# Reordered Mamba pair pipeline: head-pair output deferred at group starts, first pair's decay work queued behind a conv, and higher priority for the input-projection weight split

A Trainium2 kernel in Tile, reviewed for correctness before it was run.

## The reference

~~~python
import math
import jax, jax.numpy as jnp
from jax import lax
import numpy as np
D_MODEL = 1024
BATCH = 1
SEQ = 512
DEPTH = 2
N_A_LAYERS = DEPTH // 2
N_B_LAYERS = DEPTH - N_A_LAYERS
SSM_EXPAND = 2
SSM_D_INNER = SSM_EXPAND * D_MODEL
SSM_HEAD_DIM = 64
SSM_HEADS = SSM_D_INNER // SSM_HEAD_DIM
SSM_GROUPS = 4
SSM_HEADS_PER_GROUP = SSM_HEADS // SSM_GROUPS
SSM_STATE = 128
SSM_CONV = 4
SSM_CHUNK = 128
SSM_CONV_DIM = SSM_D_INNER + 2 * SSM_GROUPS * SSM_STATE
SSM_IN_DIM = 2 * SSM_D_INNER + 2 * SSM_GROUPS * SSM_STATE + SSM_HEADS
SB_HEADS = 16
SB_HEAD_DIM = 64
SB_WIDTH = SB_HEADS * SB_HEAD_DIM
SB_BLOCK = 128
D_FF = 2816
FFN_CONV = 3
PLE_DIM = 256
NORM_EPS = 1e-6
SSM_NORM_EPS = 1e-5
kernel_name = "yoco_mamba2_stickbreak_hybrid"
def rms_norm(x, gain, eps=NORM_EPS):
    xf = x.astype(jnp.float32)
    y = xf * lax.rsqrt(jnp.mean(xf * xf, axis=-1, keepdims=True) + eps)
    return (y * gain.astype(jnp.float32)).astype(x.dtype)
def causal_depthwise_conv(u, w, b):
    k = w.shape[0]
    out = lax.conv_general_dilated(
        u, w[:, None, :].astype(u.dtype), window_strides=(1,), padding=[(k - 1, 0)],
        dimension_numbers=("NWC", "WIO", "NWC"), feature_group_count=u.shape[-1])
    return out + b.astype(u.dtype)
def ssd_chunked(x, dt, a, b_mat, c_mat):
    bsz, seq = x.shape[0], x.shape[1]
    nc, L = seq // SSM_CHUNK, SSM_CHUNK
    G, R, P, N = SSM_GROUPS, SSM_HEADS_PER_GROUP, SSM_HEAD_DIM, SSM_STATE
    xr = (x * dt[..., None]).reshape(bsz, nc, L, G, R, P)
    br = b_mat.reshape(bsz, nc, L, G, N)
    cr = c_mat.reshape(bsz, nc, L, G, N)
    a_dt = (dt * a).reshape(bsz, nc, L, G, R).transpose(0, 1, 3, 4, 2)
    a_cs = jnp.cumsum(a_dt, axis=-1)
    tri = jnp.tril(jnp.ones((L, L), dtype=bool))
    decay_in = jnp.exp(jnp.where(tri, a_cs[..., :, None] - a_cs[..., None, :], -jnp.inf))
    cb = jnp.einsum("bclgn,bcsgn->bcgls", cr, br)
    y_diag = jnp.einsum("bcgls,bcgrls,bcsgrp->bclgrp", cb, decay_in, xr)
    decay_states = jnp.exp(a_cs[..., -1:] - a_cs)
    states = jnp.einsum("bclgn,bcgrl,bclgrp->bcgrpn", br, decay_states, xr)
    states = jnp.concatenate([jnp.zeros_like(states[:, :1]), states], axis=1)
    chunk_sum = jnp.pad(a_cs[..., -1].transpose(0, 2, 3, 1), ((0, 0), (0, 0), (0, 0), (1, 0)))
    chunk_cs = jnp.cumsum(chunk_sum, axis=-1)
    tri_c = jnp.tril(jnp.ones((nc + 1, nc + 1), dtype=bool))
    decay_chunk = jnp.exp(jnp.where(tri_c, chunk_cs[..., :, None] - chunk_cs[..., None, :], -jnp.inf))
    new_states = jnp.einsum("bgrzc,bcgrpn->bzgrpn", decay_chunk, states)
    prev_states = new_states[:, :-1]
    y_off = jnp.einsum("bclgn,bcgrpn,bcgrl->bclgrp", cr, prev_states, jnp.exp(a_cs))
    return (y_diag + y_off).reshape(bsz, seq, SSM_HEADS, P)
def mamba2_mixer(h, in_proj, conv_w, conv_b, dt_bias, a_log, d_skip, norm_w, out_proj):
    bsz, seq, _ = h.shape
    zxbcdt = h @ in_proj
    z = zxbcdt[..., :SSM_D_INNER]
    xbc = zxbcdt[..., SSM_D_INNER:SSM_D_INNER + SSM_CONV_DIM]
    dt_raw = zxbcdt[..., SSM_D_INNER + SSM_CONV_DIM:]
    xbc = jax.nn.silu(causal_depthwise_conv(xbc, conv_w, conv_b)).astype(jnp.float32)
    xs = xbc[..., :SSM_D_INNER].reshape(bsz, seq, SSM_HEADS, SSM_HEAD_DIM)
    bm = xbc[..., SSM_D_INNER:SSM_D_INNER + SSM_GROUPS * SSM_STATE].reshape(bsz, seq, SSM_GROUPS, SSM_STATE)
    cm = xbc[..., SSM_D_INNER + SSM_GROUPS * SSM_STATE:].reshape(bsz, seq, SSM_GROUPS, SSM_STATE)
    dt = jax.nn.softplus(dt_raw.astype(jnp.float32) + dt_bias.astype(jnp.float32))
    a = -jnp.exp(a_log.astype(jnp.float32))
    y = ssd_chunked(xs, dt, a, bm, cm) + xs * d_skip.astype(jnp.float32)[:, None]
    g = (y.reshape(bsz, seq, SSM_D_INNER) * jax.nn.silu(z.astype(jnp.float32))).reshape(bsz, seq, SSM_GROUPS, -1)
    g = g * lax.rsqrt(jnp.mean(g * g, axis=-1, keepdims=True) + SSM_NORM_EPS)
    g = g.reshape(bsz, seq, SSM_D_INNER) * norm_w.astype(jnp.float32)
    return g.astype(h.dtype) @ out_proj
def stick_breaking_attention(q, k, v):
    seq = q.shape[1]
    scale = SB_HEAD_DIM ** -0.5
    outs = []
    for blk in range(seq // SB_BLOCK):
        q0 = blk * SB_BLOCK
        q1 = q0 + SB_BLOCK
        z = jnp.einsum("bthd,bshd->bhts", q[:, q0:q1], k[:, :q1]).astype(jnp.float32) * scale
        causal = (q0 + jnp.arange(SB_BLOCK))[:, None] > jnp.arange(q1)[None, :]
        log_beta = jax.nn.log_sigmoid(z)
        log_keep = jnp.where(causal, jax.nn.log_sigmoid(-z), 0.0)
        log_rest = lax.cumsum(log_keep, axis=3, reverse=True) - log_keep
        w = jnp.where(causal, jnp.exp(log_beta + log_rest), 0.0)
        outs.append(jnp.einsum("bhts,bshd->bthd", w.astype(v.dtype), v[:, :q1]))
    return jnp.concatenate(outs, axis=1)
def conv_glu_ffn(h, w_up, conv_w, conv_b, w_down):
    u = causal_depthwise_conv(h @ w_up, conv_w, conv_b)
    gate, val = jnp.split(u, 2, axis=-1)
    return (jax.nn.silu(gate) * val) @ w_down
def per_layer_embedding(h, p_i, norm_gain, w_gate, w_proj):
    gate = jax.nn.sigmoid(rms_norm(h, norm_gain) @ w_gate)
    return gate * (p_i @ w_proj)
def setup_inputs(seed: int = 0) -> dict:
    key = jax.random.key(seed)
    ks = iter(jax.random.split(key, 32))
    def normal(shape, scale):
        return scale * jax.random.normal(next(ks), shape, jnp.float32)
    def gain(shape):
        return 1.0 + normal(shape, 0.02)
    x = normal((BATCH, SEQ, D_MODEL), 1.0)
    p = normal((DEPTH, BATCH, SEQ, PLE_DIM), 1.0)
    attn_norm = gain((DEPTH, D_MODEL))
    ffn_norm = gain((DEPTH, D_MODEL))
    ple_norm = gain((DEPTH, D_MODEL))
    ssm_in_proj = normal((N_A_LAYERS, D_MODEL, SSM_IN_DIM), D_MODEL ** -0.5)
    ssm_conv_w = normal((N_A_LAYERS, SSM_CONV, SSM_CONV_DIM), SSM_CONV ** -0.5)
    ssm_conv_b = normal((N_A_LAYERS, SSM_CONV_DIM), 0.01)
    u = jax.random.uniform(next(ks), (N_A_LAYERS, SSM_HEADS), jnp.float32)
    dt0 = jnp.exp(u * (math.log(0.1) - math.log(0.001)) + math.log(0.001))
    ssm_dt_bias = dt0 + jnp.log(-jnp.expm1(-dt0))
    ssm_a_log = jnp.log(jax.random.uniform(next(ks), (N_A_LAYERS, SSM_HEADS), jnp.float32, 1.0, 16.0))
    ssm_d = 1.0 + normal((N_A_LAYERS, SSM_HEADS), 0.1)
    ssm_norm = gain((N_A_LAYERS, SSM_D_INNER))
    ssm_out_proj = normal((N_A_LAYERS, SSM_D_INNER, D_MODEL), SSM_D_INNER ** -0.5)
    kv_norm = gain((D_MODEL,))
    w_kv = normal((D_MODEL, 2 * SB_WIDTH), D_MODEL ** -0.5)
    w_q = normal((N_B_LAYERS, D_MODEL, SB_WIDTH), D_MODEL ** -0.5)
    w_o = normal((N_B_LAYERS, SB_WIDTH, D_MODEL), SB_WIDTH ** -0.5)
    ffn_up = normal((DEPTH, D_MODEL, 2 * D_FF), D_MODEL ** -0.5)
    ffn_conv_w = normal((DEPTH, FFN_CONV, 2 * D_FF), FFN_CONV ** -0.5)
    ffn_conv_b = normal((DEPTH, 2 * D_FF), 0.01)
    ffn_down = normal((DEPTH, D_FF, D_MODEL), D_FF ** -0.5)
    ple_gate = normal((DEPTH, D_MODEL, D_MODEL), D_MODEL ** -0.5)
    ple_proj = normal((DEPTH, PLE_DIM, D_MODEL), PLE_DIM ** -0.5)
    final_norm = gain((D_MODEL,))
    return {"x": x, "p": p, "attn_norm": attn_norm, "ffn_norm": ffn_norm, "ple_norm": ple_norm,
            "ssm_in_proj": ssm_in_proj, "ssm_conv_w": ssm_conv_w, "ssm_conv_b": ssm_conv_b,
            "ssm_dt_bias": ssm_dt_bias, "ssm_a_log": ssm_a_log, "ssm_d": ssm_d,
            "ssm_norm": ssm_norm, "ssm_out_proj": ssm_out_proj, "kv_norm": kv_norm, "w_kv": w_kv,
            "w_q": w_q, "w_o": w_o, "ffn_up": ffn_up, "ffn_conv_w": ffn_conv_w,
            "ffn_conv_b": ffn_conv_b, "ffn_down": ffn_down, "ple_gate": ple_gate,
            "ple_proj": ple_proj, "final_norm": final_norm}
def reference(x, p, attn_norm, ffn_norm, ple_norm, ssm_in_proj, ssm_conv_w, ssm_conv_b,
              ssm_dt_bias, ssm_a_log, ssm_d, ssm_norm, ssm_out_proj, kv_norm, w_kv,
              w_q, w_o, ffn_up, ffn_conv_w, ffn_conv_b, ffn_down, ple_gate, ple_proj,
              final_norm):
    bsz, seq, _ = x.shape
    h = x
    k_shared = None
    v_shared = None
    for i in range(DEPTH):
        hn = rms_norm(h, attn_norm[i])
        if i < N_A_LAYERS:
            mix = mamba2_mixer(hn, ssm_in_proj[i], ssm_conv_w[i], ssm_conv_b[i], ssm_dt_bias[i],
                               ssm_a_log[i], ssm_d[i], ssm_norm[i], ssm_out_proj[i])
        else:
            j = i - N_A_LAYERS
            q = (hn @ w_q[j]).reshape(bsz, seq, SB_HEADS, SB_HEAD_DIM)
            o = stick_breaking_attention(q, k_shared, v_shared)
            mix = o.reshape(bsz, seq, SB_WIDTH) @ w_o[j]
        h = h + mix
        h = h + conv_glu_ffn(rms_norm(h, ffn_norm[i]), ffn_up[i], ffn_conv_w[i], ffn_conv_b[i], ffn_down[i])
        h = h + per_layer_embedding(h, p[i], ple_norm[i], ple_gate[i], ple_proj[i])
        if i == N_A_LAYERS - 1:
            kv = rms_norm(h, kv_norm) @ w_kv
            k_shared = kv[..., :SB_WIDTH].reshape(bsz, seq, SB_HEADS, SB_HEAD_DIM)
            v_shared = kv[..., SB_WIDTH:].reshape(bsz, seq, SB_HEADS, SB_HEAD_DIM)
    return rms_norm(h, final_norm)
_drawn_inputs = setup_inputs
def setup_inputs(seed=0):
    import zlib
    import numpy as np
    out = dict(_drawn_inputs(seed))
    spreads = {}
    factors = {'ffn_norm': 4.099,
     'ple_norm': 64.0,
     'ssm_conv_b': 4.947,
     'ssm_norm': 3.84,
     'kv_norm': 21.193,
     'ffn_conv_b': 8.0,
     'final_norm': 8.49}
    for name, (base, spread) in spreads.items():
        noise = np.random.default_rng([zlib.crc32(name.encode()), seed]).standard_normal(out[name].shape)
        drawn = base * np.exp(spread * noise) if base else spread * noise
        out[name] = __import__('jax').numpy.asarray(drawn.astype(out[name].dtype))
    for name, factor in factors.items():
        out[name] = (out[name] * factor).astype(out[name].dtype)
    return out
~~~

## The kernel before

This version passed the check below.

~~~python
from contextlib import ExitStack, nullcontext
from functools import partial
import numpy as np
import concourse.bass as bass
import concourse.tile as tile
from concourse import mybir
from concourse._compat import with_exitstack
F32 = mybir.dt.float32
F32R = mybir.dt.float32r
AF = mybir.ActivationFunctionType
ALU = mybir.AluOpType
P = 128
T = 512
NCH = 4
KD = 8
NG = 4
NHEAD = 32
PRI = 60
MASKED = -(2.0 ** 100)
def _plan():
    def full(name, kt, ms):
        return [(name, k, m) for m in ms for k in range(kt)]
    o = full("in", 8, list(range(32, 40)) + [16, 17, 18, 19, 20])
    for q in range(11):
        o += full("in", 8, [q, 21 + q])
    o += full("in", 8, range(11, 16))
    o += [("out", k, m) for m in range(3) for k in range(8)]
    o += [("out", k, m) for m in range(3) for k in range(8, 12)] + full("out", 12, [3])
    o += [("out", k, m) for m in range(4) for k in range(12, 16)]
    o += full("out", 16, range(4, 8))
    for i in "01":
        o += full("up" + i, 8, [f for j in range(22) for f in (j, 22 + j)])
        o += full("dn" + i, 22, range(8))
        o += full("pp" + i, 2, range(8))
        o += full("pg" + i, 8, range(8))
        if i == "0":
            o += full("q", 8, [0]) + full("k", 8, [0]) + full("v", 8, [0])
            o += full("q", 8, [1])
            for p in range(8):
                if p < 7:
                    o += full("k", 8, [p + 1]) + full("v", 8, [p + 1])
                if p < 6:
                    o += full("q", 8, [p + 2])
            o += full("o", 6, range(3)) + [("o", 6, m) for m in range(3)] + full("o", 7, [3, 4, 5])
            o += [("o", 7, m) for m in range(6)] + full("o", 8, [6, 7])
    assert len(o) % 8 == 0
    return o
PLAN = _plan()
NUNIT = len(PLAN) // 8
PRM = {}
_o = 0
for _n, _w in (
    ("fn0", 8), ("pn0", 8), ("an1", 8), ("fn1", 8), ("pn1", 8), ("kvn", 8), ("fin", 8),
    ("scw", 96), ("scb", 24), ("fcw0", 132), ("fcb0", 44), ("fcw1", 132), ("fcb1", 44),
    ("snw", 16), ("dsk", 16), ("dtb", 32), ("alog", 32),
):
    PRM[_n] = (_o, _o + _w)
    _o += _w
NPRM = _o
class Weights:
    def __init__(self, nc, pool, src, ahead=2):
        self.nc, self.pool, self.src, self.ahead = nc, pool, src, ahead
        self.units, self.made, self.pos, self.gains = {}, 0, 0, {}
    def make(self, u, between=None):
        nc = self.nc
        raw = self.pool.tile([P, 8, P], F32, tag="raw", name="raw", bufs=3)
        cuts = 2 if u < 1 else 1
        parts = [slice(c * 8 // cuts, (c + 1) * 8 // cuts) for c in range(cuts)]
        for c, part in enumerate(parts):
            nc.sync.dma_start(
                out=raw[:, part].rearrange("p k m -> p (k m)"),
                in_=self.src[u][:, c * KD * P // cuts:(c + 1) * KD * P // cuts],
            )
            if between:
                between()
        name = PLAN[8 * u][0]
        if name in self.gains:
            nc.gpsimd.tensor_tensor(
                out=raw, in0=raw, in1=self.gains[name].unsqueeze(2).to_broadcast([P, 8, P]), op=ALU.mult
            )
        hi = self.pool.tile([P, 8, P], F32R, tag="whi", name="whi", bufs=3)
        lo = self.pool.tile([P, 8, P], F32R, tag="wlo", name="wlo", bufs=3)
        for c, part in enumerate(parts):
            e = nc.gpsimd if u == 0 and c else nc.vector
            nc.scalar.copy(out=hi[:, part], in_=raw[:, part])
            e.tensor_tensor(out=lo[:, part], in0=raw[:, part], in1=hi[:, part].bitcast(F32), op=ALU.subtract)
        self.units[u] = (hi, lo)
    def next(self, what):
        assert PLAN[self.pos] == what, (PLAN[self.pos], what)
        u, i = divmod(self.pos, 8)
        while self.made < min(NUNIT, u + 1 + self.ahead):
            self.make(self.made)
            self.made += 1
        self.pos += 1
        hi, lo = self.units[u]
        return hi[:, i], lo[:, i]
@with_exitstack
def tile_yoco(ctx: ExitStack, tc: tile.TileContext, xT, pT, prm, cst, csb, wdt, wts, out, dbg=None):
    nc = tc.nc
    V, G, A, PE = nc.vector, nc.gpsimd, nc.scalar, nc.tensor
    const = ctx.enter_context(tc.tile_pool(name="const", bufs=1))
    wp = ctx.enter_context(tc.tile_pool(name="wp", bufs=3))
    sb = ctx.enter_context(tc.tile_pool(name="sb", bufs=1))
    dram = ctx.enter_context(tc.tile_pool(name="dram", bufs=1, space=bass.MemoryType.DRAM))
    ps = ctx.enter_context(tc.tile_pool(name="ps", bufs=1, space=bass.MemoryType.PSUM))
    ctx.enter_context(tc.manual_schedule(engines={mybir.EngineType.PE}))
    def H(dt=F32, shape=(P, T), name="h"):
        return sb.tile(list(shape), dt, tag="H", name=name, bufs=44)
    def S(tag, bufs, dt=F32, name=None):
        return sb.tile([P, T], dt, tag=tag, name=name or tag, bufs=bufs)
    def acc_bank(name="acc"):
        return ps.tile([P, T], F32, tag="acc", name=name, bufs=3)
    def aux_bank(name="aux"):
        return ps.tile([P, T], F32, tag="aux", name=name, bufs=5)
    wg = const.tile([P, KD + KD * NHEAD], F32, name="wg")
    nc.sync.dma_start(out=wg, in_=wdt)
    ga, wd = wg[:, 0:KD], wg[:, KD:].rearrange("p (k m) -> p k m", k=KD)
    wdr = const.tile([P, KD, 2 * NHEAD], F32R, name="wdr")
    A.copy(out=wdr[:, :, 0:NHEAD], in_=wd)
    V.tensor_tensor(
        out=wdr[:, :, NHEAD:], in0=wd, in1=wdr[:, :, 0:NHEAD].bitcast(F32), op=ALU.subtract
    )
    xt, xl = [], iter(range(KD))
    def load_x():
        for _ in range(KD // 2):
            x_k = sb.tile([P, T], F32, tag="X", name="x_k", bufs=8)
            nc.sync.dma_start(out=x_k, in_=xT[:, next(xl)])
            xt.append(x_k)
    wt = Weights(nc, wp, wts)
    wt.make(0, load_x)
    wt.made = 1
    pm = const.tile([P, NPRM], F32, name="pm")
    ct = const.tile([P, 288], F32, name="ct")
    ident, tri, id2 = ct[:, 0:128], ct[:, 128:256], ct[:, 256:288]
    onesr = const.tile([P, P], F32R, name="onesr")
    ones = onesr.bitcast(F32)
    mhalf = const.tile([P, 4], F32, name="mhalf")
    G.memset(mhalf, -0.5)
    def par(n):
        return pm[:, PRM[n][0]:PRM[n][1]]
    hi_act = [None]
    def split(src, gain=None, hi_eng="a", lo_eng="v", hi=None, lo=None):
        hi = hi or H(F32R, name="hi")
        lo = lo or H(F32R, name="lo")
        if gain is None:
            (A.copy if hi_eng == "a" else V.tensor_copy)(out=hi, in_=src)
            (V if lo_eng == "v" else G).tensor_tensor(out=lo, in0=src, in1=hi.bitcast(F32), op=ALU.subtract)
        else:
            if hi_eng == "a":
                hi_act[0] = A.activation(out=hi, in_=src, func=AF.Identity, scale=gain)
            else:
                V.tensor_scalar(out=hi, in0=src, scalar1=gain, scalar2=None, op0=ALU.mult)
            V.scalar_tensor_tensor(
                out=lo, in0=src, scalar=gain, in1=hi.bitcast(F32), op0=ALU.mult, op1=ALU.subtract
            )
        return hi, lo
    def product(acc, name, m, ks, rhs, start=True, stop=True, hooks=None):
        ks = list(ks)
        for n, k in enumerate(ks):
            if hooks and n in hooks:
                hooks[n]()
            wh, wl = wt.next((name, k, m))
            xh, xl = rhs[k]
            PE.matmul(acc, lhsT=wl, rhs=xh, start=start and n == 0, stop=False)
            PE.matmul(acc, lhsT=wh, rhs=xl, start=False, stop=False)
            PE.matmul(acc, lhsT=wh, rhs=xh, start=False, stop=stop and n == len(ks) - 1)
    class Norm:
        def __init__(self, n, eps, kt, late=False):
            self.n, self.eps, self.kt, self.k, self.r = n, eps, kt, 0, None
            self.late, self.acc = late, S("acc_sq", 1)
        def add(self, src, cuts=1):
            last = self.k == self.kt - 1
            t = self.acc if self.k == 0 else S("sq", 2)
            for c in range(cuts):
                cs = slice(c * T // cuts, (c + 1) * T // cuts)
                A.activation(out=t[:, cs], in_=src[:, cs], func=AF.Square)
            self.sq = t
            if self.k and not (last and self.late):
                G.tensor_tensor(out=self.acc, in0=self.acc, in1=t, op=ALU.add)
            self.k += 1
        def sums(self):
            pt = aux_bank("nsum")
            for n, a in enumerate([self.acc, self.sq] if self.late else [self.acc]):
                for c in range(NCH):
                    PE.matmul(
                        pt[:, c:c + 1], lhsT=a[:, c * P:(c + 1) * P], rhs=ones[:, 0:1],
                        start=n == 0 and c == 0, stop=n == int(self.late) and c == NCH - 1, skip_group_check=True,
                    )
            with tc.high_priority(offset=100):
                self.scales(pt)
        def scales(self, pt):
            ms = const.tile([P, NCH], F32, tag="ms", name="ms", bufs=2)
            V.tensor_scalar(
                out=ms, in0=pt[:, 0:NCH], scalar1=1.0 / self.n, scalar2=self.eps, op0=ALU.mult, op1=ALU.add
            )
            G.tensor_tensor(out=ms, in0=ms, in1=mhalf, op=ALU.pow)
            cut = [slice(c * P, (c + 1) * P) for c in range(NCH)]
            if self.late:
                self.dg = [S("dg", 2)]
                for c, cs in enumerate(cut):
                    if c % 2:
                        A.activation(out=self.dg[0][:, cs], in_=ident, func=AF.Identity, scale=ms[:, c:c + 1])
                    else:
                        V.tensor_scalar(
                            out=self.dg[0][:, cs], in0=ident, scalar1=ms[:, c:c + 1], scalar2=None, op0=ALU.mult
                        )
                return
            hi, lo = self.dg = S("dg", 2, F32R), S("dg", 2, F32R)
            for c, cs in enumerate(cut):
                V.tensor_scalar(out=hi[:, cs], in0=ident, scalar1=ms[:, c:c + 1], scalar2=None, op0=ALU.mult)
                V.scalar_tensor_tensor(
                    out=lo[:, cs], in0=ident, scalar=ms[:, c:c + 1], in1=hi[:, cs].bitcast(F32),
                    op0=ALU.mult, op1=ALU.subtract,
                )
        def spread(self):
            self.pr = aux_bank("nspr")
            for n, a in enumerate(self.dg):
                PE.matmul(
                    self.pr, lhsT=ones if self.late else onesr, rhs=a, start=n == 0, stop=n == len(self.dg) - 1
                )
            self.r = S("r", 2)
            A.copy(out=self.r, in_=self.pr)
    def residual(k, acc, norm, gain):
        V.tensor_tensor(out=xt[k], in0=acc, in1=xt[k], op=ALU.add)
        r = split(xt[k], gain)
        norm.add(xt[k])
        return r
    LO = [slice(0, 64), slice(64, 128)]
    n0 = Norm(1024, 1e-6, KD)
    xg = []
    for k in range(KD):
        xg.append(split(xt[k], ga[:, k:k + 1], hi_eng="va"[k % 2]))
    last_hi = hi_act[0]
    dt_ps = aux_bank()
    b0 = acc_bank()
    for k in range(KD):
        for i in range(2):
            PE.matmul(
                dt_ps[0:64], lhsT=wdr[:, k], rhs=xg[k][i], start=k == 0 and i == 0, stop=k == KD - 1 and i == 1,
            )
        product(b0, "in", 32, [k], xg, start=k == 0, stop=k == KD - 1)
    for k in range(KD):
        with tc.issue_after(last_hi.ins) if k > 2 else nullcontext():
            n0.add(xt[k])
    nc.sync.dma_start(out=ct, in_=cst)
    nc.sync.dma_start(out=pm, in_=prm)
    V.tensor_scalar(out=onesr, in0=ident, scalar1=0.0, scalar2=1.0, op0=ALU.mult, op1=ALU.add)
    for a in (par("scw"), par("scb")):
        V.tensor_scalar(out=a, in0=a, scalar1=0.5, scalar2=None, op0=ALU.mult)
    for i in "01":
        cw = par("fcw" + i).rearrange("p (j two k) -> p j two k", two=2, k=3)[:, :, 0]
        cb = par("fcb" + i).rearrange("p (j two) -> p j two", two=2)[:, :, 0]
        V.tensor_scalar(out=cw, in0=cw, scalar1=0.5, scalar2=None, op0=ALU.mult)
        V.tensor_scalar(out=cb, in0=cb, scalar1=0.5, scalar2=None, op0=ALU.mult)
    def conv(acc, r, w, b, taps, f):
        t = S("t", 2)
        V.tensor_tensor(out=t, in0=acc, in1=r, op=ALU.mult)
        c = S("c", 3)
        A.activation(
            out=c, in_=t, func=AF.Identity, scale=w[:, f * taps + taps - 1:f * taps + taps], bias=b[:, f:f + 1]
        )
        for s in range(1, taps):
            i = f * taps + taps - 1 - s
            V.scalar_tensor_tensor(
                out=c[:, s:], in0=t[:, :T - s], scalar=w[:, i:i + 1], in1=c[:, s:], op0=ALU.mult, op1=ALU.add
            )
        return c
    def xbc_ps(f, hooks=None):
        acc = acc_bank()
        product(acc, "in", 16 + f, range(KD), xg, hooks=hooks)
        return acc
    def xbc(f, acc=None):
        acc = acc or xbc_ps(f)
        with tc.high_priority(offset=PRI):
            return silu_conv(f, acc)
    def silu_conv(f, acc):
        c = conv(acc, n0.r, par("scw"), par("scb"), 4, f)
        th = S("th", 1)
        A.activation(out=th, in_=c, func=AF.Tanh)
        o = H(name="xbc") if f < 16 else sb.tile([P, T], F32, tag="X", name="bc", bufs=8)
        V.scalar_tensor_tensor(out=o, in0=th, scalar=1.0, in1=c, op0=ALU.add, op1=ALU.mult)
        return o
    b1 = xbc_ps(17)
    b2 = xbc_ps(18, hooks={0: n0.sums, 6: n0.spread})
    dtr = S("e", 3, name="dtr")
    with tc.high_priority(offset=200):
        V.tensor_tensor(out=dtr[0:64], in0=dt_ps[0:64], in1=n0.r[0:64], op=ALU.mult)
    bT = [xbc(16, b0), xbc(17, b1), xbc(18, b2)]
    tok = H(shape=(P, 4, P), name="tok")
    dt, acs, dst, esum = (tok[:, i] for i in range(4))
    tmp = S("d", 6, name="tmp").rearrange("p (i m) -> p i m", m=P)
    xd, u, sx, q_ = (tmp[:, i] for i in range(4))
    tm2 = S("d", 6, name="tm2").rearrange("p (i m) -> p i m", m=P)
    s2, mx, ea, adt = (tm2[:, i] for i in range(4))
    def dt_part1():
        pt = aux_bank()
        for c in range(NCH):
            PE.matmul(
                pt[:, c * 32:(c + 1) * 32], lhsT=dtr[0:64, c * P:(c + 1) * P], rhs=id2[0:64], start=True, stop=True
            )
        with tc.high_priority(offset=400):
            dt_chain(pt)
    def dt_chain(pt):
        V.tensor_tensor(
            out=xd.rearrange("p (c h) -> p c h", c=NCH), in0=pt[:, 0:P].rearrange("p (c h) -> p c h", c=NCH),
            in1=par("dtb").unsqueeze(1).to_broadcast([P, NCH, NHEAD]), op=ALU.add,
        )
        V.tensor_scalar(out=mx, in0=xd, scalar1=0.0, scalar2=None, op0=ALU.max)
        V.scalar_tensor_tensor(out=u, in0=mx, scalar=-2.0, in1=xd, op0=ALU.mult, op1=ALU.add)
        A.activation(out=u, in_=u, func=AF.Exp)
        V.tensor_scalar(out=sx, in0=u, scalar1=2.0, scalar2=None, op0=ALU.add)
        V.reciprocal(out=sx, in_=sx)
        V.tensor_tensor(out=sx, in0=sx, in1=u, op=ALU.mult)
        V.tensor_tensor(out=s2, in0=sx, in1=sx, op=ALU.mult)
        V.tensor_scalar(out=q_, in0=s2, scalar1=1.0 / 15, scalar2=None, op0=ALU.mult)
        for k in (13, 11, 9, 7, 5, 3):
            V.scalar_tensor_tensor(out=q_, in0=q_, scalar=1.0 / k, in1=s2, op0=ALU.add, op1=ALU.mult)
        V.scalar_tensor_tensor(out=q_, in0=q_, scalar=1.0, in1=sx, op0=ALU.add, op1=ALU.mult)
        V.scalar_tensor_tensor(out=dt, in0=q_, scalar=2.0, in1=mx, op0=ALU.mult, op1=ALU.add)
        A.activation(out=ea[:, 0:NHEAD], in_=par("alog"), func=AF.Exp)
        V.scalar_tensor_tensor(
            out=adt.rearrange("p (c h) -> p c h", c=NCH), in0=dt.rearrange("p (c h) -> p c h", c=NCH), scalar=-1.0,
            in1=ea[:, 0:NHEAD].unsqueeze(1).to_broadcast([P, NCH, NHEAD]), op0=ALU.mult, op1=ALU.mult,
        )
    def dt_part2():
        pa = aux_bank()
        PE.matmul(pa[:, 0:P], lhsT=tri, rhs=adt, start=True, stop=True)
        PE.matmul(pa[:, P:2 * P], lhsT=ones, rhs=adt, start=True, stop=True)
        V.tensor_copy(out=acs, in_=pa[:, 0:P])
        V.tensor_tensor(out=dst, in0=pa[:, P:2 * P], in1=acs, op=ALU.subtract)
        A.activation(out=dst, in_=dst, func=AF.Exp)
        A.activation(out=esum, in_=pa[:, P:2 * P], func=AF.Exp)
    rows = dram.tile([NHEAD, T], F32, name="rows")
    def dt_part3():
        pr = aux_bank()
        for c in range(NCH):
            PE.transpose(out=pr[0:NHEAD, c * P:(c + 1) * P], in_=acs[:, c * 32:(c + 1) * 32], identity=ident)
        rs = S("t", 2, name="rs")
        V.tensor_copy(out=rs[0:NHEAD], in_=pr[0:NHEAD])
        nc.sync.dma_start(out=rows, in_=rs[0:NHEAD])
    bT.append(xbc(19, xbc_ps(19, hooks={3: dt_part1})))
    cT = [xbc(20), xbc(21), xbc(22, xbc_ps(22, hooks={6: dt_part2})), xbc(23)]
    def heads(a, g):
        return lambda c: a[:, c * 32 + g * 8:c * 32 + g * 8 + 8].unsqueeze(2).to_broadcast([P, 8, 64])
    def v8(a):
        return a.rearrange("p (h d) -> p h d", h=8)
    xs = {}
    GRP, ROWS, PAIR = {}, {}, {}
    def grp_a(g):
        pcb = aux_bank("pcb")
        for c in range(NCH):
            cs = slice(c * P, (c + 1) * P)
            PE.matmul(pcb[:, cs], lhsT=bT[g][:, cs], rhs=cT[g][:, cs], start=True, stop=True)
        cb = H(name="cb")
        V.tensor_tensor(
            out=cb.rearrange("p (c l) -> p c l", c=NCH), in0=pcb.rearrange("p (c l) -> p c l", c=NCH),
            in1=tri.unsqueeze(1).to_broadcast([P, NCH, P]), op=ALU.mult,
        )
        pb = aux_bank("pb")
        for c in range(NCH - 1):
            PE.transpose(out=pb[:, c * P:(c + 1) * P], in_=bT[g][:, c * P:(c + 1) * P], identity=ident)
        btok = H(name="btok")
        A.copy(out=btok[:, 0:3 * P], in_=pb[:, 0:3 * P])
        GRP[g] = dict(cb=cb, btok=btok, xr=[], xrd=[], prev=[None])
    def grp_x(g, c):
        px = aux_bank("px")
        for j in range(4):
            PE.transpose(out=px[:, j * P:(j + 1) * P], in_=xs[4 * g + j][:, c * P:(c + 1) * P], identity=ident)
        x_c = H(name="xr")
        with tc.high_priority(offset=150):
            V.tensor_tensor(out=v8(x_c), in0=v8(px), in1=heads(dt, g)(c), op=ALU.mult)
            GRP[g]["xr"].append(x_c)
            if c < NCH - 1:
                xd_c = H(name="xrd")
                G.tensor_tensor(out=v8(xd_c), in0=v8(x_c), in1=heads(dst, g)(c), op=ALU.mult)
                GRP[g]["xrd"].append(xd_c)
    def grp_s(g, c):
        G_ = GRP[g]
        pst = aux_bank("pst")
        PE.matmul(pst, lhsT=G_["btok"][:, c * P:(c + 1) * P], rhs=G_["xrd"][c], start=True, stop=True)
        st = H(name="st")
        if c == 0:
            A.copy(out=st, in_=pst)
        else:
            G.tensor_tensor(out=v8(st), in0=v8(G_["prev"][c]), in1=heads(esum, g)(c), op=ALU.mult)
            V.tensor_tensor(out=st, in0=pst, in1=st, op=ALU.add)
        G_["prev"].append(st)
    def load_rows(q):
        ROWS[q] = []
        for h in (2 * q, 2 * q + 1):
            d = S("d", 6)
            nc.sync.dma_start(out=d, in_=rows[h:h + 1].to_broadcast([P, T]))
            ROWS[q].append(d)
    def pair_a(q):
        g, j = divmod(q, 4)
        cb = GRP[g]["cb"]
        mts = []
        e = S("e", 3)
        for i in range(2):
            h = 2 * q + i
            d = ROWS[q][i]
            A.activation(out=e[LO[i], P:], in_=d[LO[i], P:], func=AF.Exp)
            for c in range(NCH):
                cs = slice(c * P, (c + 1) * P)
                A.activation(
                    out=d[:, cs], in_=d[:, cs], func=AF.Relu, scale=-1.0, bias=acs[:, c * 32 + h:c * 32 + h + 1]
                )
            A.activation(out=d, in_=d, func=AF.Exp, scale=-1.0)
            (G if i else V).tensor_tensor(out=d, in0=d, in1=cb, op=ALU.mult)
            mts.append(d)
        PAIR[q] = (mts, e)
    def pair_b(q, sz):
        g, j = divmod(q, 4)
        mts, e = PAIR.pop(q)
        xr, prev = GRP[g]["xr"], GRP[g]["prev"]
        py = aux_bank("py")
        for c in range(NCH):
            for i in range(2):
                PE.matmul(
                    py[i * 64:(i + 1) * 64, c * P:(c + 1) * P], lhsT=xr[c][:, (2 * j + i) * 64:(2 * j + i + 1) * 64],
                    rhs=mts[i][:, c * P:(c + 1) * P], start=True, stop=True,
                )
        po = aux_bank("po")
        for c in range(1, NCH):
            cs = slice(c * P, (c + 1) * P)
            PE.matmul(po[:, cs], lhsT=prev[c][:, j * P:(j + 1) * P], rhs=cT[g][:, cs], start=True, stop=True)
        V.tensor_tensor(out=e[:, P:], in0=po[:, P:], in1=e[:, P:], op=ALU.mult)
        y = H(name="y")
        V.scalar_tensor_tensor(
            out=y, in0=xs[q], scalar=par("dsk")[:, q:q + 1], in1=py, op0=ALU.mult, op1=ALU.add
        )
        G.tensor_tensor(out=y[:, P:], in0=y[:, P:], in1=e[:, P:], op=ALU.add)
        V.scalar_tensor_tensor(out=y, in0=sz, scalar=0.5, in1=y, op0=ALU.mult, op1=ALU.mult)
        return y
    def z_tile(q, hooks=None):
        acc = acc_bank()
        product(acc, "in", q, range(KD), xg, hooks=hooks)
        t = S("t", 2)
        V.tensor_tensor(out=t, in0=acc, in1=n0.r, op=ALU.mult)
        th = S("th", 1)
        A.activation(out=th, in_=t, func=AF.Tanh, scale=0.5)
        o = H(name="sz")
        V.scalar_tensor_tensor(out=o, in0=th, scalar=1.0, in1=t, op0=ALU.add, op1=ALU.mult)
        return o
    gn = [None] * 16
    gts, gnorm = {}, {}
    def grp_norm(g):
        for j in range(4):
            f = 4 * g + j
            V.scalar_tensor_tensor(
                out=gts[f], in0=gts[f], scalar=par("snw")[:, f:f + 1], in1=gnorm[g].r, op0=ALU.mult, op1=ALU.mult
            )
            if dbg:
                dbg("g", f, gts[f])
            gn[f] = split(gts[f], hi=S("ot", 8, F32R) if f < 8 else None)
    for j in range(4):
        xs[j] = xbc(j, xbc_ps(j, hooks={0: dt_part3}) if j == 0 else None)
        if j == 1:
            load_rows(0)
            load_rows(1)
        if j == 2:
            grp_a(0)
    xs[4] = xbc(4)
    pair_a(0)
    szs = {}
    accs = []
    nrm = Norm(1024, 1e-6, KD)
    for q in range(16):
        g, j = divmod(q, 4)
        if j == 0:
            gnorm[g] = Norm(512, 1e-5, 4)
        if 0 < q < 15:
            load_rows(q + 1)
        hk = {1: gnorm[g - 1].sums, 7: gnorm[g - 1].spread} if j == 1 and g else None
        if j == 0:
            hk = {n: partial(grp_x, g, c) for c, n in enumerate((3, 4, 5, 6) if g else (4, 5, 6, 7))}
        if q < 11:
            szs[q] = z_tile(q, hooks=hk)
        elif q < 13:
            szs[2 * q - 11] = z_tile(2 * q - 11, hooks=hk)
        elif q == 13:
            szs[15] = z_tile(15, hooks=hk)
        else:
            accs.append(acc_bank())
            product(accs[-1], "out", q - 13, range(8), gn, stop=False)
        if j == 1 and g:
            grp_norm(g - 1)
        if q < 15:
            pair_a(q + 1)
        if j == 1 and g < 3:
            grp_a(g + 1)
        hx = {n: partial(grp_s, g, c) for c, n in enumerate((1, 3, 5) if g else (3, 5, 7))} if j == 0 else None
        if q < 11:
            xs[q + 5] = xbc(q + 5, xbc_ps(q + 5, hooks=hx))
        elif q < 13:
            szs[2 * q - 10] = z_tile(2 * q - 10, hooks=hx)
        gts[q] = pair_b(q, szs.pop(q))
        gnorm[g].add(gts[q])
        if q == 13:
            accs.append(acc_bank())
            product(accs[-1], "out", 0, range(8), gn, stop=False)
    for k in range(KD):
        xt[k] = sb.tile([P, T], F32, tag="X", name="x_k", bufs=8)
        nc.sync.dma_start(out=xt[k], in_=xT[:, k])
    product(accs[0], "out", 0, range(8, 12), gn, start=False, stop=False)
    product(accs[1], "out", 1, range(8, 12), gn, start=False, stop=False)
    product(accs[2], "out", 2, range(8, 12), gn, start=False, stop=False, hooks={0: gnorm[3].sums})
    accs.append(aux_bank("acc3"))
    product(accs[3], "out", 3, range(12), gn, stop=False, hooks={2: gnorm[3].spread})
    grp_norm(3)
    xg = []
    def res_out(m, acc):
        xg.append(residual(m, acc, nrm, par("fn0")[:, m:m + 1]))
        if dbg:
            dbg("x1", m, xt[m])
    for m in range(4):
        product(accs[m], "out", m, range(12, 16), gn, start=False)
        res_out(m, accs[m])
    for m in range(4, KD):
        acc = acc_bank()
        product(acc, "out", m, range(16), gn)
        res_out(m, acc)
    def layer_tail(i, xg, nrm, nrm_next, next_split):
        h, cs, wait = [], [], []
        def glu(acc, f):
            cs.append(conv(acc, nrm.r, par(f"fcw{i}"), par(f"fcb{i}"), 3, f))
            if f % 2:
                c0, c1 = cs[-2:]
                th = S("th", 1)
                A.activation(out=th, in_=c0, func=AF.Tanh)
                V.scalar_tensor_tensor(out=th, in0=th, scalar=1.0, in1=c0, op0=ALU.add, op1=ALU.mult)
                hf = S("d", 6, name="hf")
                G.tensor_tensor(out=hf, in0=th, in1=c1, op=ALU.mult)
                h.append(split(hf))
        for f in range(44):
            acc = acc_bank()
            m = f // 2 + 22 * (f % 2)
            product(acc, f"up{i}", m, range(KD), xg, hooks={0: {7: nrm.sums}, 1: {6: nrm.spread}}.get(f))
            wait.append((acc, f))
            if f >= 1:
                for a_ in wait:
                    glu(*a_)
                wait = []
        nrm = Norm(1024, 1e-6, KD)
        pk = []
        for k in range(2):
            p_k = S("e", 3, name="p_k") if k else S("t", 2, name="p_k")
            nc.sync.dma_start(out=p_k, in_=pT[i][:, k])
            hi, lo = S("d", 6, F32R, name="ph"), S("d", 6, F32R, name="pl")
            A.copy(out=hi, in_=p_k)
            V.tensor_tensor(out=lo, in0=p_k, in1=hi.bitcast(F32), op=ALU.subtract)
            pk.append((hi, lo))
        xg = []
        for m in range(KD):
            acc = acc_bank()
            product(acc, f"dn{i}", m, range(22), h)
            xg.append(residual(m, acc, nrm, par(f"pn{i}")[:, m:m + 1]))
            if dbg:
                dbg(f"xf{i}", m, xt[m])
        pp = []
        for m in range(KD):
            acc = acc_bank()
            product(acc, f"pp{i}", m, range(2), pk)
            pp_m = H(name="pp")
            A.copy(out=pp_m, in_=acc)
            pp.append(pp_m)
        nrm.sums()
        res = []
        for m in range(KD):
            acc = acc_bank()
            product(acc, f"pg{i}", m, range(KD), xg, hooks={6: nrm.spread} if m == 0 else None)
            t = S("t", 2)
            cuts = 1 if next_split or m < KD - 1 else 2
            for c in range(cuts):
                cs = slice(c * T // cuts, (c + 1) * T // cuts)
                V.tensor_tensor(out=t[:, cs], in0=acc[:, cs], in1=nrm.r[:, cs], op=ALU.mult)
                A.activation(out=t[:, cs], in_=t[:, cs], func=AF.Tanh, scale=0.5)
            for c in range(cuts):
                cs = slice(c * T // cuts, (c + 1) * T // cuts)
                V.scalar_tensor_tensor(
                    out=t[:, cs], in0=t[:, cs], scalar=1.0, in1=pp[m][:, cs], op0=ALU.add, op1=ALU.mult
                )
                V.scalar_tensor_tensor(
                    out=xt[m][:, cs], in0=t[:, cs], scalar=0.5, in1=xt[m][:, cs], op0=ALU.mult, op1=ALU.add
                )
            if next_split:
                res.append(split(xt[m]))
            nrm_next.add(xt[m], cuts)
            if not next_split:
                res.append(H(name="xo"))
                A.activation(out=res[m], in_=xt[m], func=AF.Identity, scale=par("fin")[:, m:m + 1])
            if dbg:
                dbg(f"xp{i}", m, xt[m])
        return res
    n_kv = Norm(1024, 1e-6, KD)
    wt.gains = {"q": par("an1"), "k": par("kvn"), "v": par("kvn")}
    xg = layer_tail(0, xg, nrm, n_kv, True)
    cbt = S("d", 6, name="cbt")
    nc.sync.dma_start(out=cbt, in_=csb)
    cr = H(F32R, name="cr")
    A.copy(out=cr, in_=cbt)
    ntri, nones, mask = cr[:, 0:128], cr[:, 128:256], cr[:, 256:512]
    identr = const.tile([P, P], F32R, name="identr")
    A.copy(out=identr, in_=ident)
    qs, ks, vs = {}, {}, {}
    def proj(name, m, hooks=None):
        acc = acc_bank()
        product(acc, name, m, range(KD), xg, hooks=hooks)
        return acc
    def q_split(p, acc):
        t = S("t", 2)
        V.scalar_tensor_tensor(out=t, in0=acc, scalar=0.125, in1=n_kv.r, op0=ALU.mult, op1=ALU.mult)
        qs[p] = []
        for i in range(2):
            me, ot = LO[i], LO[1 - i]
            qh, ql = H(F32R, name="qh"), H(F32R, name="ql")
            V.tensor_copy(out=qh[me], in_=t[me])
            V.tensor_copy(out=qh[ot], in_=t[me])
            V.tensor_tensor(out=ql[me], in0=t[me], in1=qh[me].bitcast(F32), op=ALU.subtract)
            V.tensor_copy(out=ql[ot], in_=ql[me].bitcast(F32))
            qs[p].append((qh, ql))
    def k_split(p, acc):
        t = S("t", 2)
        V.tensor_tensor(out=t, in0=acc, in1=n_kv.r, op=ALU.mult)
        ks[p] = []
        for i in range(2):
            me, ot = LO[i], LO[1 - i]
            kk = H(F32R, name="kk")
            V.tensor_copy(out=kk[me], in_=t[me])
            V.tensor_tensor(out=kk[ot], in0=t[me], in1=kk[me].bitcast(F32), op=ALU.subtract)
            ks[p].append(kk)
    def v_evac(p, acc):
        t = S("t", 2, name="v")
        V.tensor_tensor(out=t, in0=acc, in1=n_kv.r, op=ALU.mult)
        vs[p] = t
    def v_split(p):
        t = vs[p]
        pv = acc_bank("pv")
        for c in range(NCH):
            PE.transpose(out=pv[:, c * P:(c + 1) * P], in_=t[:, c * P:(c + 1) * P], identity=ident)
        pv4 = pv.rearrange("p (c i d) -> p c i d", c=NCH, i=2)
        vs[p] = []
        for i in range(2):
            vv = H(F32R, shape=(P, NCH, 2, 64), name="vv")
            A.copy(out=vv[:, :, 0], in_=pv4[:, :, i])
            V.tensor_tensor(out=vv[:, :, 1], in0=pv4[:, :, i], in1=vv[:, :, 0].bitcast(F32), op=ALU.subtract)
            vs[p].append(vv)
    PARTS = [[(0, 2, 0), (1, 2, 256)], [(0, 3, 0), (0, 1, 128)], [(1, 3, 0), (1, 1, 128)], [(0, 0, 0)], [(1, 0, 0)]]
    def scores(p, parts):
        z = aux_bank("z")
        for n, (i, b, c0) in enumerate(parts):
            w = T - b * P
            for m in range(2):
                PE.matmul(
                    z[:, c0:c0 + w], lhsT=ks[p][i][:, b * P:(b + 1) * P], rhs=qs[p][i][m][:, b * P:],
                    start=n == 0 and m == 0, stop=False, skip_group_check=True,
                )
        cols = [c0 for _, _, c0 in parts]
        if len(cols) == 1:
            PE.matmul(z[:, 0:P], lhsT=identr, rhs=mask[:, 0:P], start=False, stop=True, skip_group_check=True)
        else:
            zz = z.rearrange("p (a b) -> p a b", b=cols[1])[:, 0:2, 0:P]
            PE.matmul(
                zz, lhsT=identr, rhs=mask.rearrange("p (a b) -> p a b", b=P),
                start=False, stop=True, skip_group_check=True,
            )
        return z
    def att_a(p):
        zs, es, sp = [], [], []
        for n, parts in enumerate(PARTS):
            z = scores(p, parts)
            e = S("d", 6, name="e") if n < 3 else S("c", 3, name="e")
            A.activation(out=e, in_=z, func=AF.Abs)
            last = A.activation(out=e, in_=e, func=AF.Exp, scale=-1.0)
            zs.append(z)
            es.append(e)
        with tc.issue_after(last.ins):
            for z, e in zip(zs, es):
                ln = A.activation(out=e, in_=e, func=AF.Ln, bias=1.0)
        for z, e in zip(zs, es):
            V.scalar_tensor_tensor(out=e, in0=z, scalar=0.0, in1=e, op0=ALU.max, op1=ALU.add)
            hi, lo = H(F32R, name="sh"), H(F32R, name="sl")
            V.tensor_copy(out=hi, in_=e)
            G.tensor_tensor(out=lo, in0=e, in1=hi.bitcast(F32), op=ALU.subtract)
            sp.append((hi, lo))
        return zs, sp, ln
    def att_b(p, zs, sp, ln):
        s2, sa, sc = sp[0], sp[1], sp[2]
        more = {
            1: [(384, 512, sa, 0), (256, 512, s2, 0)],
            0: [(128, 256, sa, 0), (384, 512, sc, 0)],
            2: [(384, 512, sc, 0), (256, 512, s2, 256)],
            3: [(128, 512, sa, 128), (256, 512, s2, 0), (384, 512, sa, 0)],
            4: [(128, 512, sc, 128), (256, 512, s2, 256), (384, 512, sc, 0)],
        }
        ws = {}
        for n in (1, 0, 2, 3, 4):
            z = zs[n]
            mm = [(z, ntri, s_) for s_ in sp[n]]
            for c0, c1, t_, f0 in more[n]:
                mm += [(z[:, c0:c1], nones, s_[:, f0:f0 + c1 - c0]) for s_ in t_]
            for k, (o_, l_, r_) in enumerate(mm):
                PE.matmul(o_, lhsT=l_, rhs=r_, start=False, stop=k == len(mm) - 1, skip_group_check=True)
            w = S("c", 3, name="w")
            with tc.issue_after(ln.ins):
                A.activation(out=w, in_=z, func=AF.Exp)
            hi, lo = H(F32R, name="wh"), H(F32R, name="wl")
            V.tensor_copy(out=hi, in_=w)
            (V if n > 2 else G).tensor_tensor(out=lo, in0=w, in1=hi.bitcast(F32), op=ALU.subtract)
            ws[n] = (hi, lo)
        return ws
    o_t = []
    def att_c(p, ws, bank=acc_bank):
        ot = S("e", 3)
        for i in range(2):
            po = bank("pav")
            mm = []
            for b, t_, f0 in ((0, ws[3 + i], 0), (1, ws[1 + i], 128), (2, ws[0], i * 256), (3, ws[1 + i], 0)):
                mm += [(po[:, b * P:], vs[p][i][:, b], s_[:, f0:f0 + T - b * P]) for s_ in t_]
            for n, (o_, l_, r_) in enumerate(mm):
                PE.matmul(
                    o_, lhsT=l_.rearrange("p a d -> p (a d)"), rhs=r_, start=n == 0, stop=n == len(mm) - 1,
                )
            tp = S("th", 1, name="tp")
            with tc.high_priority(offset=300):
                A.copy(out=tp[0:64], in_=po[64:128])
                V.tensor_tensor(out=ot[LO[i]], in0=po[0:64], in1=tp[0:64], op=ALU.add)
        if dbg:
            dbg("o", p, ot)
        o_t.append(split(ot, hi_eng="v", lo_eng="g" if p < 7 else "v", lo=S("ot", 8, F32R)))
    qa = proj("q", 0)
    ka = proj("k", 0, hooks={2: n_kv.sums})
    va = proj("v", 0, hooks={1: n_kv.spread})
    q_split(0, qa)
    k_split(0, ka)
    v_evac(0, va)
    qa = proj("q", 1)
    v_split(0)
    q_split(1, qa)
    ws = None
    for p in range(8):
        zz = att_a(p)
        if p:
            att_c(p - 1, ws)
        if p < 7:
            kp = proj("k", p + 1)
            with tc.high_priority(offset=200):
                k_split(p + 1, kp)
            vp = proj("v", p + 1)
            with tc.high_priority(offset=200):
                v_evac(p + 1, vp)
        if p == 7:
            for m in (1, 2):
                accs.append(acc_bank())
                product(accs[m], "o", m, range(6), o_t, stop=False)
        ws = att_b(p, *zz)
        if p < 7:
            v_split(p + 1)
        if p < 6:
            q_split(p + 2, proj("q", p + 2))
        if p == 6:
            accs = [acc_bank()]
            product(accs[0], "o", 0, range(6), o_t, stop=False)
    for m in range(3):
        product(accs[m], "o", m, [6], o_t, start=False, stop=False)
    for m in (3, 4):
        accs.append(aux_bank("acc_o"))
        product(accs[m], "o", m, range(7), o_t, stop=False)
    att_c(7, ws, aux_bank)
    accs.append(aux_bank("acc_o"))
    product(accs[5], "o", 5, range(7), o_t, stop=False)
    nrm = Norm(1024, 1e-6, KD)
    xg = []
    for m in range(KD):
        if m < 6:
            acc = accs[m]
            product(acc, "o", m, [7], o_t, start=False)
        else:
            acc = acc_bank()
            product(acc, "o", m, range(KD), o_t)
        xg.append(residual(m, acc, nrm, par("fn1")[:, m:m + 1]))
        if dbg:
            dbg("x4", m, xt[m])
    n_f = Norm(1024, 1e-6, KD, late=True)
    xo = layer_tail(1, xg, nrm, n_f, False)
    n_f.sums()
    n_f.spread()
    for k in range(KD):
        g = k in (1, 4, 6)
        (G if g else V).tensor_tensor(out=xo[k], in0=xo[k], in1=n_f.r if g else n_f.pr, op=ALU.mult)
        nc.sync.dma_start(out=out[:, k], in_=xo[k])
def _feat(v):
    return np.ascontiguousarray(v.reshape(-1, P, *v.shape[1:]).swapaxes(0, 1)).reshape(P, -1)
def _layout(i):
    a = {k: np.asarray(v) for k, v in i.items()}
    d = {}
    d["xT"] = np.ascontiguousarray(a["x"][0].T.reshape(KD, P, T).transpose(1, 0, 2))
    d["pT"] = np.ascontiguousarray(a["p"][:, 0].transpose(0, 2, 1).reshape(2, 2, P, T).transpose(0, 2, 1, 3))
    up_order = [o for j in range(22) for o in (j, 22 + j)]
    cols = []
    for l in range(2):
        cols += [_feat(a["attn_norm"][l])] if l else []
        cols += [_feat(a["ffn_norm"][l]), _feat(a["ple_norm"][l])]
    cols += [_feat(a["kv_norm"]), _feat(a["final_norm"])]
    cols += [_feat(a["ssm_conv_w"][0].T), _feat(a["ssm_conv_b"][0])]
    for l in range(2):
        cw = a["ffn_conv_w"][l].T.reshape(44, P, 3)[up_order].reshape(-1, 3)
        cb = a["ffn_conv_b"][l].reshape(44, P)[up_order].reshape(-1)
        cols += [_feat(cw), _feat(cb)]
    cols += [_feat(a["ssm_norm"][0]), _feat(np.repeat(a["ssm_d"][0], 64))]
    cols += [np.broadcast_to(a["ssm_dt_bias"][0], (P, 32)), np.broadcast_to(a["ssm_a_log"][0], (P, 32))]
    d["prm"] = np.ascontiguousarray(np.concatenate(cols, axis=1))
    r = np.arange(P)
    ident = np.eye(P, dtype=np.float32)
    tri = (r[:, None] <= r[None, :]).astype(np.float32)
    id2 = ((r[:, None] % 32 == np.arange(32)[None, :]) & (r[:, None] < 64)).astype(np.float32)
    d["cst"] = np.concatenate([ident, tri, id2], axis=1)
    ntri = -(r[:, None] >= r[None, :]).astype(np.float32)
    mask = np.where(r[:, None] >= r[None, :], np.float32(MASKED), np.float32(0.0)).astype(np.float32)
    d["csb"] = np.concatenate([ntri, -np.ones((P, P), np.float32), mask, mask], axis=1)
    w = a["ssm_in_proj"][0]
    d["wdt"] = np.concatenate([_feat(a["attn_norm"][0]), _feat(w[:, 5120:])], axis=1)
    mats = {
        "in": w[:, :5120],
        "out": a["ssm_out_proj"][0], "q": a["w_q"][0], "k": a["w_kv"][:, :1024], "v": a["w_kv"][:, 1024:],
        "o": a["w_o"][0],
    }
    for l in range(2):
        mats[f"up{l}"], mats[f"dn{l}"] = a["ffn_up"][l], a["ffn_down"][l]
        mats[f"pg{l}"], mats[f"pp{l}"] = a["ple_gate"][l], a["ple_proj"][l]
    wts = np.empty((NUNIT, P, 8, P), np.float32)
    for n, (name, k, m) in enumerate(PLAN):
        wts[n // 8, :, n % 8] = mats[name][k * P:(k + 1) * P, m * P:(m + 1) * P]
    d["wts"] = wts.reshape(NUNIT, P, 8 * P)
    return d
_ORDER = ["xT", "pT", "prm", "cst", "csb", "wdt", "wts"]
def kernel(**inputs):
    import concourse.bacc as _bacc
    import concourse.tile as _tile
    from concourse.bass_utils import run_bass_kernel_spmd as _run
    lay = _layout(inputs)
    nc = _bacc.Bacc("TRN2", target_bir_lowering=False, num_devices=1)
    arrays, args = {}, []
    for name in _ORDER:
        arrays[f"in_{name}"] = lay[name]
        args.append(nc.dram_tensor(f"in_{name}", lay[name].shape, F32, kind="ExternalInput").ap())
    args.append(nc.dram_tensor("out_0", (P, KD, T), F32, kind="ExternalOutput").ap())
    with _tile.TileContext(nc) as tc:
        tile_yoco(tc, *args)
    r = _run(nc, [arrays], core_ids=[0])
    got = np.asarray(r.results[0]["out_0"])
    return np.ascontiguousarray(got.transpose(2, 1, 0).reshape(1, T, KD * P))
~~~

## The change

The change smooths the state-space phase around group boundaries. At the first pair of each group, `pair_b` and its norm contribution move to the next trip, so the state matmuls and chunk updates have a whole projection's time to finish. The first pair's decay work is traced before `xbc(4)` and tied behind the last conv's ACT and DVE instructions. The hi/lo split of the "in" weights gets a higher scheduling priority so that the PE does not wait for weights.

~~~diff
--- before.py
+++ after.py
@@ -57,9 +57,10 @@
     PRM[_n] = (_o, _o + _w)
     _o += _w
 NPRM = _o
 class Weights:
-    def __init__(self, nc, pool, src, ahead=2):
+    def __init__(self, tc, pool, src, ahead=2):
+        self.tc, nc = tc, tc.nc
         self.nc, self.pool, self.src, self.ahead = nc, pool, src, ahead
         self.units, self.made, self.pos, self.gains = {}, 0, 0, {}
     def make(self, u, between=None):
         nc = self.nc
@@ -81,10 +82,11 @@
         hi = self.pool.tile([P, 8, P], F32R, tag="whi", name="whi", bufs=3)
         lo = self.pool.tile([P, 8, P], F32R, tag="wlo", name="wlo", bufs=3)
         for c, part in enumerate(parts):
             e = nc.gpsimd if u == 0 and c else nc.vector
-            nc.scalar.copy(out=hi[:, part], in_=raw[:, part])
-            e.tensor_tensor(out=lo[:, part], in0=raw[:, part], in1=hi[:, part].bitcast(F32), op=ALU.subtract)
+            with self.tc.high_priority(offset=120) if name == "in" and u > 2 else nullcontext():
+                nc.scalar.copy(out=hi[:, part], in_=raw[:, part])
+                e.tensor_tensor(out=lo[:, part], in0=raw[:, part], in1=hi[:, part].bitcast(F32), op=ALU.subtract)
         self.units[u] = (hi, lo)
     def next(self, what):
         assert PLAN[self.pos] == what, (PLAN[self.pos], what)
         u, i = divmod(self.pos, 8)
@@ -125,9 +127,9 @@
         for _ in range(KD // 2):
             x_k = sb.tile([P, T], F32, tag="X", name="x_k", bufs=8)
             nc.sync.dma_start(out=x_k, in_=xT[:, next(xl)])
             xt.append(x_k)
-    wt = Weights(nc, wp, wts)
+    wt = Weights(tc, wp, wts)
     wt.make(0, load_x)
     wt.made = 1
     pm = const.tile([P, NPRM], F32, name="pm")
     ct = const.tile([P, 288], F32, name="ct")
@@ -272,14 +274,15 @@
     def xbc(f, acc=None):
         acc = acc or xbc_ps(f)
         with tc.high_priority(offset=PRI):
             return silu_conv(f, acc)
+    conv_end = []
     def silu_conv(f, acc):
         c = conv(acc, n0.r, par("scw"), par("scb"), 4, f)
         th = S("th", 1)
-        A.activation(out=th, in_=c, func=AF.Tanh)
+        at = A.activation(out=th, in_=c, func=AF.Tanh)
         o = H(name="xbc") if f < 16 else sb.tile([P, T], F32, tag="X", name="bc", bufs=8)
-        V.scalar_tensor_tensor(out=o, in0=th, scalar=1.0, in1=c, op0=ALU.add, op1=ALU.mult)
+        conv_end[:] = [at, V.scalar_tensor_tensor(out=o, in0=th, scalar=1.0, in1=c, op0=ALU.add, op1=ALU.mult)]
         return o
     b1 = xbc_ps(17)
     b2 = xbc_ps(18, hooks={0: n0.sums, 6: n0.spread})
     dtr = S("e", 3, name="dtr")
@@ -459,12 +462,16 @@
             load_rows(0)
             load_rows(1)
         if j == 2:
             grp_a(0)
+    with tc.issue_after(conv_end[0].ins), tc.issue_after(conv_end[1].ins):
+        pair_a(0)
     xs[4] = xbc(4)
-    pair_a(0)
     szs = {}
     accs = []
+    def do_pair(q):
+        gts[q] = pair_b(q, szs.pop(q))
+        gnorm[q // 4].add(gts[q])
     nrm = Norm(1024, 1e-6, KD)
     for q in range(16):
         g, j = divmod(q, 4)
         if j == 0:
@@ -482,24 +489,26 @@
             szs[15] = z_tile(15, hooks=hk)
         else:
             accs.append(acc_bank())
             product(accs[-1], "out", q - 13, range(8), gn, stop=False)
+        if j == 1:
+            do_pair(q - 1)
         if j == 1 and g:
             grp_norm(g - 1)
         if q < 15:
             pair_a(q + 1)
         if j == 1 and g < 3:
             grp_a(g + 1)
-        hx = {n: partial(grp_s, g, c) for c, n in enumerate((1, 3, 5) if g else (3, 5, 7))} if j == 0 else None
+        hx = {n: partial(grp_s, g, c) for c, n in enumerate((3, 5, 7))} if j == 0 else None
         if q < 11:
             xs[q + 5] = xbc(q + 5, xbc_ps(q + 5, hooks=hx))
         elif q < 13:
             szs[2 * q - 10] = z_tile(2 * q - 10, hooks=hx)
-        gts[q] = pair_b(q, szs.pop(q))
-        gnorm[g].add(gts[q])
         if q == 13:
             accs.append(acc_bank())
             product(accs[-1], "out", 0, range(8), gn, stop=False)
+        if j:
+            do_pair(q)
     for k in range(KD):
         xt[k] = sb.tile([P, T], F32, tag="X", name="x_k", bufs=8)
         nc.sync.dma_start(out=xt[k], in_=xT[:, k])
     product(accs[0], "out", 0, range(8, 12), gn, start=False, stop=False)
~~~

## The check

The check is the build for the chip, then a run in the instruction-level simulator with its race detector on. The run must end, and the outputs must be finite and agree with the reference within bounds. The ways it can end:

A. it passes
B. a data race: two accesses to the same memory (SBUF, PSUM or DRAM) that nothing orders, a PSUM bank conflict among them
C. a semaphore race: a wait that different increments can meet, or an increment or clear that is not ordered with a wait and can change what the wait sees
D. deadlock or hang: instructions wait on each other for ever, whether the build finds the cycle, the simulator stops, or the run times out
E. NaN or inf turns up in an output or on the way
F. wrong values: finite, but they differ from the reference by more than the check allows
G. a read of memory that was never written or still holds another tile's data, or an access out of bounds
H. the build refuses the kernel: no space, an operand or instruction that the hardware rules do not allow, or a check of the builder such as low-precision accumulation
I. the chip stops the program with an error

## The review, before the run

The arithmetic is unchanged; only trace order, priorities and the NoSync edges of two `issue_after` contexts move. The risks are therefore a missing producer, slot exhaustion with the PE in manual order, and builder handling of the new contexts.

**Weight stream.** `wt.next` asserts against `PLAN`. `pair_a`, `pair_b` and `do_pair` consume no weights. The order `xbc(4)`, then z(q) and xs(q+5), then z 11 to 15, then "out" 0, 1, 2 is kept. At q=13 "out" 0 now precedes `do_pair(13)`; it needs only `gn[0..7]`, finished at q=5 and q=9.

**Every pair runs once.** `if j: do_pair(q)` covers j=1..3. `if j == 1: do_pair(q - 1)` covers 0, 4, 8, 12. `szs[12]` is made at q=11 and popped at q=13. `prev` is filled by the `grp_s` hooks at j=0, before the deferred `pair_b` reads it. Those hooks at 3, 5, 7 fall inside an eight-step product.

**Group norm.** `acc_sq` has one slot. `gnorm[g].add` for pair 4g now comes after `gnorm[g-1].sums` in the trace, whereas the old order traced it before. The adds still run in order 4g to 4g+3, so `k == 0` initialises `acc`. All four precede the `sums` hook of the next group.

**Tag "d", 6 slots.** At j=1, PAIR[q-1], PAIR[q] and the fresh ROWS[q+1] take exactly 6, and `do_pair(q-1)` then frees 2. At q=1, `tmp` and `tm2` have already had their last reads in `dt_chain` and `dt_part2`. Tag "e" (3 slots) peaks at 2, because `do_pair(q-1)` precedes `pair_a(q+1)`.

**Tag "H", 44 slots, the tightest count.**
- End of q=8: xg 16, tok 1, xs 6, gts 4, gn lo 4, cb 1, xr 4, st 3, sz 1, total 40.
- q=9: sz9 makes 41 and y8 makes 42, falling to 40. `grp_norm(1)` swaps gts for lo, `grp_a(3)` gives 42, xs14 gives 43 and y9 gives 44, falling to 42.
- q=10: sz10 makes 43, `pair_a(11)` drops cb2, xs15 makes 43 and y10 makes 44, falling to 42.
- q=11: sz11 and sz12 make 44. The py and po matmuls of pair 11 release xr and st before y11 is written.
- q=12: 36 plus xr and xrd gives 43, and sz13 makes 44. Each st replaces an xrd, btok3 goes, and sz14 makes 44.
- Previously y12 came here as a 45th tile and had to wait for the later z_tile(15) to release xg. Now y12 comes after z_tile(15) has released the 16 xg tiles, so pressure falls.

Trace order is therefore feasible for each tag, which closes the slot deadlock.

**PSUM.** py and po are drained within `pair_b`. px, pst, nsum and nspr are drained locally too, so five aux banks suffice. The three acc banks see the same sequence. Hooked matmuls write other banks than the open product, so no accumulation group loses its bits.

**`issue_after`.** `conv_end` holds the Tanh and the final DVE instruction of xs[3], since `xbc(3)` is the last conv traced before `pair_a(0)`. The edges point from earlier to later trace order, so no cycle arises. They join instructions with no shared data, so no needed semaphore is displaced. ROWS[0], `acs` and `cb` of group 0 all exist by then.

**Priority.** `high_priority(offset=120)` wraps only the hi copy and lo subtract for u > 2. Tag order keeps the units in sequence, and `ahead=2` with three slots is unchanged. The context is not entered inside another one on this path.

**Uninitialised reads.** `e[:, 0:P]` remains unwritten and unread. `prev[0]` is None and c starts at 1.

**Numerics.** Each value comes from the same operations in the same accumulation order.

The place that deserves the least trust is the pair of nested `issue_after` contexts, a form the earlier version did not use. Each filters by its own engine, so nesting should be harmless. The exact fit of 44 H tiles and 6 d tiles comes next.

Chances: A 0.92, B 0.01, C 0.01, D 0.03, E 0.003, F 0.01, G 0.005, H 0.01, I 0.002.

Forecast: A

## The result

The version passed the check. It also gave the right result on a Trainium2 chip.

## An earlier try

An earlier version of this change deadlocked:

~~~text
DeadlockException: Deadlock detected!
Tile x_k_2976 (needed by I-2977, InstDMACopy from kernel.py::513) is waiting for a slot of tag 'X' of pool 'sb' (bufs=8); all of that tag's slots are held by bc_545, bc_587, x_k_2964, x_k_2966, x_k_2968, x_k_2970, x_k_2972, x_k_2974.
Tile d_2671 (needed by I-2672, InstDMACopy from kernel.py::395) is waiting for a slot of tag 'd' (without tag= or offset=, a tile's tag is its name) of pool 'sb' (bufs=6); all of that tag's slots are held by d_2275, d_2277, d_2394, d_2396, d_2509, d_2511.
Tile e_2605 (needed by I-2606, InstActivation from kernel.py::405) is waiting for a slot of tag 'e' (without tag= or offset=, a tile's tag is its name) of pool 'sb' (bufs=3); all of that tag's slots are held by e_2205, e_2337, e_2456.
[cut]
~~~

From that version to this one:

~~~diff
--- before.py
+++ after.py
@@ -490,7 +490,7 @@
         else:
             accs.append(acc_bank())
             product(accs[-1], "out", q - 13, range(8), gn, stop=False)
-        if 0 < q < 14:
+        if j == 1:
             do_pair(q - 1)
         if j == 1 and g:
             grp_norm(g - 1)
@@ -506,7 +506,7 @@
         if q == 13:
             accs.append(acc_bank())
             product(accs[-1], "out", 0, range(8), gn, stop=False)
-        if q > 12:
+        if j:
             do_pair(q)
     for k in range(KD):
         xt[k] = sb.tile([P, T], F32, tag="X", name="x_k", bufs=8)
~~~

## Why

**Slots decide this change, and the earlier try shows it.** PE runs in written order (`tc.manual_schedule(engines={mybir.EngineType.PE})`), and tiles of one tag are first written in code order. A tile that finds its tag full is stuck if every release left depends on that tile.

**Tag "H", 44 slots.** In both versions trip 8 ends with 40 held: xg 16, tok 1, xs 6, gts 4, gn lo 4, cb 1, xr 4, st 3 and sz 1. Trip 9 writes `sz`, `y` of pair 8, four gn lo that take the place of four gts, the cb and btok of `grp_a(3)`, and `xs[14]`.

- Here `if j:` also runs `do_pair(9)`, so trip 9 ends with 42. Trip 10 peaks at 44 and ends with 42. In trip 11 sz11 and sz12 make 44. `y` of pair 11 is a 45th tile, but its own py and po matmuls come first on PE and release xr and st of group 2.
- The earlier try had `if 0 < q < 14: do_pair(q - 1)`, so pairs 0 to 12 each trailed by a trip. Trip 9 then ends with 43, and sz10 makes 44. `y` of pair 9 can still go once `pair_a(11)` has released cb of group 2. Trip 10 ends with 43 again, and sz11 makes 44.
- `y` of pair 10 is then the 45th tile, and no such release is left. xr and st of group 2 leave only after pair 11's matmuls, and xg only after `z_tile(15)`, all later on PE.
- sz12 and the four `x_c` tiles of `grp_x(3, c)` come after that `y` in the same tag. The undrained py bank and four px banks fill all five aux banks, so pair 11's py cannot start. The ring is closed.

The printed part of the exception fits this count. The three "e" holders would be pairs 10, 11 and 12, and the six "d" holders the rows of 11, 12 and 13. e_2605 and d_2671 would be pair 13's e and pair 14's rows. In code order these waiters come after the stuck `y`, and x_k_2976 comes last, so on this count they are consequences. The H entry itself, if there was one, is in the cut part.

**Tags "d" and "e".** In a j=1 trip `load_rows(q + 1)` brings "d" to exactly six tiles, those of q-1, q and q+1. The first two leave when py of q-1 has read them. "e" holds at most three.

**Nothing is lost or doubled.** Pairs with j of 1 to 3 run under `if j:`, and pairs 0, 4, 8 and 12 under `if j == 1:`. Without that second call `grp_norm` would look up a missing `gts[4 * g]`; not run.

**Norm accumulator.** `self.late, self.acc = late, S("acc_sq", 1)` gives one slot. `gnorm[g].add` for the first pair now stands after the hook `gnorm[g - 1].sums` in the code; before the change it stood ahead of it.

**State reads.** `grp_s` at hooks 3, 5 and 7 of an eight-step product fills `prev` before `pair_b` of that group reads it.

**Contexts.** `conv_end` holds two instructions traced before `pair_a(0)`, so its edges point forward. The pass shows that the nested `issue_after` and the priority block build and keep the result right.

**Not settled.** No timing is shown, so whether the deferral, the priority or the edges help is open. Only the deferral was tried in another form; the other parts were not run separately.

## On a chip

The result says this version also gave the right output on a Trainium2 chip, so correctness there was observed, though how many runs were made is not shown. The check counts a PSUM bank conflict as a data race, an error which the Trainium skill's "PSUM — Partial Sum Buffer" says the hardware reports instead of stalling. Here each PSUM bank is a Tile tile drained by ACT or DVE under Tile's ordering, which rests on the code.

## The review in hindsight

The forecast was right, and the H count decided it. The review walked from the end of trip 8 through trip 12 tile by tile and named the release that `y` of pair 11 needs: "The py and po matmuls of pair 11 release xr and st before y11 is written." That is the difference from the earlier try, where `y` of pair 10 stood in that place and its slot depended on pair 11.

Its counts for "d" and for the group norm hold as well.

One ranking looks off beside the earlier try. It named the nested `issue_after` contexts as the place of least trust and put the exact fit of H and d tiles next. The earlier try failed on slots, so the 44-slot tag was the narrow place: deferring pairs 0 to 12 by one trip, not only the first of each group, used up the margin.

## What to carry to other kernels

When a change delays a consumer by a loop trip, recount every slot-limited tag at each trip that fills it, tile by tile in code order, with the old and the new position of the consumer. For each tile that exceeds the slots, name the instruction that frees its slot and check that this instruction does not stand behind the waiting tile through a same-tag tile, a full PSUM tag or an in-order engine. In a deadlock print, place the listed waiters in code order, because the later ones may be only consequences.
